# A change to a kernel

A Trainium2 kernel in raw Bass. Each change is traced through the code before it is run; then its result is given, and at the end why.

## The inputs

From the reference program:

~~~python
D_MODEL = 1024
BATCH = 1
SEQ = 1024
DEPTH = 1
D_MIX = D_MODEL
SSM_WIDTH = D_MIX // 2
SSM_GROUP = 16
SSM_GROUPS = SSM_WIDTH // SSM_GROUP
SSM_STATE = 64
MLA_HEADS = 4
QK_NOPE = 128
QK_ROPE = 64
QK_DIM = QK_NOPE + QK_ROPE
V_HEAD = 128
MLA_WIDTH = MLA_HEADS * V_HEAD
Q_LORA = 256
KV_LORA = 128
PLE_DIM = 256
ROPE_THETA = 10000.0
Q_BLOCK = 128
LN_EPS = 1e-5
RMS_EPS = 1e-6
DT_MIN = 1e-3
DT_MAX = 1e-1
MAX_POS_OFFSET = 4096
DEEPNORM_ALPHA = (2 * DEPTH) ** 0.25
DEEPNORM_BETA = (8 * DEPTH) ** -0.25
IN_SPLITS = (SSM_WIDTH, SSM_WIDTH, Q_LORA, KV_LORA, QK_ROPE, MLA_WIDTH)
D_IN = sum(IN_SPLITS)
IN_SPLIT_POINTS = tuple(int(v) for v in np.cumsum(IN_SPLITS)[:-1])
GRID_W = 64
HEAD_DIM = 64
N_HEADS_DIL = 8
N_HEADS_NA = 8
WIDTH_DIL = N_HEADS_DIL * HEAD_DIM
WIDTH_NA = N_HEADS_NA * HEAD_DIM
DIL_PATTERNS = ((128, 1), (512, 4), (2048, 16))
QUERY_BLOCK = 64
NA_ROWS_MAX = 8
NA_COLS = 16
T5_BUCKETS = 32
T5_MAX_DISTANCE = 1024
D_FF = 2816
CONV_WIDTH = 3
def setup_inputs(seed=0):
    out = dict(first_inputs(seed))
    for name, value in second_inputs(seed + 1).items():
        if name != "x":
            out[name + "_2"] = value
    return out
def setup_inputs(seed=0):
    import zlib
    import numpy as np
    out = dict(_drawn_inputs(seed))
    spreads = {}
    factors = {'a_re': 64.0,
     'a_im': 64.0,
     'log_dt': 64.0,
     'b_re': 64.0,
     'b_im': 64.0,
     'c_re': 64.0,
     'c_im': 64.0,
     'b_glu': 8.0,
     'q_norm_g': 8.0,
     'kv_norm_g': 8.0,
     'g_mix_2': 8.0,
     'g_ffn_2': 3.758,
     'conv_b_2': 8.0,
     'g_final_2': 2.704}
    for name, (base, spread) in spreads.items():
        noise = np.random.default_rng([zlib.crc32(name.encode()), seed]).standard_normal(out[name].shape)
        drawn = base * np.exp(spread * noise) if base else spread * noise
        out[name] = __import__('jax').numpy.asarray(drawn.astype(out[name].dtype))
    for name, factor in factors.items():
        out[name] = (out[name] * factor).astype(out[name].dtype)
    return out
~~~

## The kernel

This version passes the check below. Parts that the changes do not touch are left out, as marked.

~~~python
import math
from contextlib import ExitStack
import numpy as np
import concourse.bass as bass
from concourse import mybir
F32 = mybir.dt.float32
I32 = mybir.dt.int32
F32R = mybir.dt.float32r
ALU = mybir.AluOpType
ACT = mybir.ActivationFunctionType
P = 128
SEQ = 1024
D = 1024
FT = D // P
BANK = 512
PAGE = 1024
# ... lines 17 to 20 left out
MASKED = -1e30
GROUPS, GC, STATE = 32, 16, 64
PAIRS = GROUPS // 2
STEP = P // GC
# ... lines 25 to 27 left out
HEADS2, HD = 8, 64
N_UP = 22
# ... lines 30 to 43 left out
def program(nc, t, out):
    with ExitStack() as ctx:
        sems = {}
        def S(name):
            if name not in sems:
                sems[name] = ctx.enter_context(nc.semaphore(name))
            return sems[name]
        front = ctx.enter_context(nc.sbuf_tensor("front", [P, FRONT * PAGE], F32))
        back = ctx.enter_context(nc.sbuf_tensor("back", [P, (PAGES - FRONT) * PAGE], F32))
        pages_at = nc.sbuf_base - PAGES * PAGE * 4
        def cols(a, b, parts=P):
            if b <= FRONT * PAGE:
                return front[0:parts, a:b]
            return back[0:parts, a - FRONT * PAGE:b - FRONT * PAGE]
# ... lines 58 to 60 left out
        ps = ctx.enter_context(nc.psum_tensor("ps", [P, 8, BANK], F32))
        def sb(name, cols, dt=F32):
            return ctx.enter_context(nc.sbuf_tensor(f"sb_{name}", [P, cols], dt))
        def page(a, n=1, off=0):
            return cols(a * PAGE + off, (a + n) * PAGE + off)
        def pages(a, n):
            return page(a, n).rearrange("p (k t) -> p k t", k=n)
        def two(b):
            return ps[:, b:b + 2, :].rearrange("p a b -> p (a b)")
        vec = sb("vec", N_VEC)
        ident = sb("ident", P)
# ... lines 72 to 118 left out
        PP, PT_IN = pages(28, FT), pages(36, 2)
        X2, X2_SUM = pages(42, FT), page(15)
        def sm(x):
# ... lines 122 to 131 stand in the diff
        _pt = 36 * PAGE
        NPT = [[cols(_pt + 768 * k + 384 * i, _pt + 768 * k + 384 * (i + 1)) for i in range(2)] for k in range(2)]
        NB = cols(38 * PAGE, 41 * PAGE).rearrange("p (b i v r c) -> p b i v r c", b=2, i=2, v=2, r=16)
        COLM = cols(41 * PAGE, 41 * PAGE + 24)
        VTR = pages(16, 4)
        MRG, GT = pages(20, FT), pages(38, 4)
        ACTV, UPB = pages(12, N_UP), pages(38, 4)
# ... lines 139 to 142 left out
        HH, HL = rounded_pages("h_high", 4, FT), rounded_pages("h_low", 42, FT)
        WR = rounded_pages("w_parts", 34, 4)
        AR = rounded_pages("ffn_parts", 38, 4)
        x_spill = nc.dram_tensor("residual", (D, SEQ), F32, kind="Internal").ap()\
# ... lines 147 to 153 stand in the diff
                view[:, bass.ds(m, 1), :].rearrange("p k t -> p (k t)")
        def one(view, m):
            return view[:, m:m + 1] if isinstance(m, int) else view[:, bass.ds(m, 1)]
# ... lines 157 to 173 left out
        def attention_pe(pe, A, bufs, items, per_turn, turns):
            SBUF, PTB = bufs
            n, step, used = len(items), 0, 0
            for what in steps_of(items, per_turn, turns):
                if what is not None:
                    if used >= 2:
                        pe.wait_ge(S(f"{A}_scores_read"), used - 1)
                    pair = two(2 * (used % 2))
                    used += 1
                if isinstance(what, str):
                    x = int(what)
                    pe.wait_ge(S(f"{A}_out_read"), (x + 1) * per_turn)
                    for k in range(8):
                        mm = pe.transpose(pair[:, k * P:(k + 1) * P], turns[x][0][:, k, :], ident[:])
                    mm.then_inc(S(f"{A}_scores"), 1)
                    continue
                i = step
                step += 1
                if i < n:
                    for c0, c1, lhsT, rhs, st, sp_ in items[i][0]:
                        mm = pe.matmul(pair[:, c0:c1], lhsT, rhs, start=st, stop=sp_)
                    mm.then_inc(S(f"{A}_scores"), 1)
                j = i - LAG
                if 0 <= j < n:
                    w = items[j][2]
                    pe.wait_ge(S(f"{A}_exp"), j + 1)
                    if j >= 1:
                        pe.wait_ge(S(f"{A}_pt_dve"), j)
                        if odd_copies(items, j - 1):
                            pe.wait_ge(S(f"{A}_pt_act"), odd_copies(items, j - 1))
                    for k in range(w // P):
                        mm = pe.transpose(two(4)[:, turned_at(k)],
                                          SBUF[j % NSB][:, k * P:(k + 1) * P], ident[:])
                    mm.then_inc(S(f"{A}_turned"), 1)
                j = i - LAG - 1
                if 0 <= j < n:
                    w, values, d = items[j][2:5]
                    pe.wait_ge(S(f"{A}_pt_dve"), j + 1)
                    if odd_copies(items, j):
                        pe.wait_ge(S(f"{A}_pt_act"), odd_copies(items, j))
                    if j >= 2:
                        pe.wait_ge(S(f"{A}_out_read"), j - 1)
                    for k in range(w // P):
                        mm = pe.matmul(ps[:, 6 + j % 2, 0:d], PTB[j % 2][:, turned_at(k)], values(k),
                                       start=k == 0, stop=k == w // P - 1)
                    mm.then_inc(S(f"{A}_out"), 1)
# ... lines 220 to 265 left out
        def attention_act(act, A, bufs, items, scale):
            SBUF, PTB = bufs
            n = len(items)
            for i in range(n + LAG):
                if i < n:
                    w = items[i][2]
                    act.wait_ge(S(f"{A}_negmax"), i + 1)
                    if i >= 4:
                        act.wait_ge(S(f"{A}_recip"), i - 3)
                    act.activation(SBUF[i % NSB][:, 0:w], SBUF[i % NSB][:, 0:w], ACT.Exp,
                                   bias=stat[:, 4 + i % 4:5 + i % 4], scale=scale,
                                   accum_out=stat[:, 8 + i % 4:9 + i % 4]).then_inc(S(f"{A}_exp"), 1)
                j = i - LAG
                if 0 <= j < n:
                    w = items[j][2]
                    if w > P:
                        h = w // P // 2 * P
                        act.wait_ge(S(f"{A}_turned"), j + 1)
                        if j >= 2:
                            act.wait_ge(S(f"{A}_out"), j - 1)
                        act.activation(PTB[j % 2][:, BANK:BANK + h], two(4)[:, BANK:BANK + h], ACT.Copy)\
                            .then_inc(S(f"{A}_pt_act"), 1)
        def scores_used(items, per_turn, turns, i):
            return [w for w in steps_of(items, per_turn, turns) if w is not None].index(i) + 1
        NSB = 3
        BUFS_1 = ([page(20), page(21), page(22)], [page(47), page(23)])
        BUFS_2 = ([page(32), page(33), page(34)], [page(35), page(36)])
        def mla_items():
            items = []
            for h in range(MLA_HEADS):
                for qb in range(8):
                    w = (qb + 1) * P
                    q = slice(qb * P, (qb + 1) * P)
                    sc = []
                    for c0 in range(0, w, BANK):
                        c1 = min(w, c0 + BANK)
                        sc.append((c0, c1, QN[:, h, q], KN[:, h, c0:c1], True, False))
                        sc.append((c0, c1, QR[:, h, q], KROT[:, c0:c1], False, True))
                    items.append((sc, CM[:, SEQ - w:SEQ], w,
                                  lambda k, h=h: VT[:, k, h * P:(h + 1) * P], P,
# ... lines 306 to 324 stand in the diff
            return hp, m, 8 * first, min(m + 2, 8) - first
        NA_UNITS, TURN_LAG, OUT_LAG = 32, 2, 3
        def by_tile(x):
            return x.rearrange("p (r m c) -> p m r c", m=8, c=8)
        def na_pe(pe):
            for u in range(NA_UNITS + OUT_LAG):
                if u < NA_UNITS:
                    hp, m, c0, n = na_unit(u)
                    if u >= 2:
                        pe.wait_ge(S("na_scores_read"), 2 * (u - 1))
                    for i in range(2):
                        h = slice(64 * i, 64 * i + 64)
                        keys = K2[h, hp, :].rearrange("p (r c) -> p r c", c=64)[:, :, c0:c0 + 8 * n]
# ... lines 338 to 341 left out
                if 0 <= t < NA_UNITS:
                    n = na_unit(t)[3]
                    pe.wait_ge(S("na_norm"), t + 1)
                    for i in range(2):
                        if t >= 1:
                            pe.wait_ge(S("na_pt_dve" if i else "na_pt_act"), t)
                        for j in range(n):
                            at = 384 * i + j * P
# ... lines 350 to 352 left out
                if 0 <= o < NA_UNITS:
                    hp, m, c0, n = na_unit(o)
# ... lines 355 to 441 left out
        def tiles_to(N, k):
            names = list(NORMS)
            return sum(NORMS[x] for x in names[:names.index(N)]) + k
# ... lines 445 to 461 left out
        def norm_pe(pe, N, kts, src, ones_, centered, T, ready=None, parts=FT):
# ... lines 463 to 493 left out
        def norm_act(act, N, kts, src, dst, gain, bias, epscol, centered, T, then=None):
# ... lines 495 to 507 left out
                act.wait_ge(S("norm_scaled"), tiles_to(N, k + 1))
# ... lines 509 to 517 left out
        def norm_dve(dve, N, kts, src, dst, centered, T):
# ... lines 519 to 526 left out
            dve.reciprocal(T[2][:, 256:512], T[2][:, 256:512]).then_inc(S("norm_rstd"), 1)
            dve.wait_ge(S("norm_spread"), norms_to(N))
            for k in range(kts):
                dve.tensor_tensor(quarters(dst(k)), quarters(src(k)), SPREAD, ALU.mult).then_inc(S("norm_scaled"), 1)
        TEMPS_1 = (page(24), page(25), page(26))
        TEMPS_2 = (page(44), page(45), page(46))
        TEMPS_3 = (page(12), page(13), page(14))
        BLOCKS_WIN = 32
# ... lines 535 to 553 stand in the diff
                sp.dma_start(ring[:, b % RING, 0:cols], src).then_inc(S(f"w_landed{b % RING}"), 16)
            def loads(base, first, srcs):
                for j, (src, cols) in enumerate(srcs):
                    if not (isinstance(first, int) and first + j < RING):
                        sp.wait_ge(S("w_used"), first + (j - RING + 1))
                    load(base + j, None, src, cols)
            def tile_of(w, m):
                return (w[bass.ds(m, 1)].rearrange("a p n -> (a p) n"), w.shape[2])
# ... lines 562 to 573 left out
            def with_ada(base, w, m0, ada0, its):
                with sp.Fori(0, its) as i:
                    blocks_ = []
                    for j in range(4):
                        blocks_ += [tile_of(w, i * 4 + (m0 + j)), tile_of(t["w_ada"], i * 4 + (ada0 + j))]
                    loads(base, i * 8 + base, blocks_)
            with_ada(B_WOUT, t["w_out"], 0, 16, 2)
# ... lines 581 to 596 stand in the diff
                            name, count = slot_free(b0 + per + j)
                            sp.wait_ge(S(name), i * more[name] + (count - more[name]))
                            load(b0 + j, None, src, cols)
# ... lines 600 to 608 stand in the diff
                .then_inc(S("colm_landed"), 16)
            for hp in range(4):
                if hp >= 2:
                    sp.wait_ge(S("na_scores_read"), 16 * (hp - 1))
                for i in range(2):
                    for r in range(16):
                        first = min(max(r - 4, 0), 8)
                        src = bass.AP(t["rpb"].tensor, (15 * (2 * hp + i) + r - first) * P + 48, [[1, 8], [P, 8], [1, 24]])
                        sp.dma_start(NB[8 * r:8 * r + 8, hp % 2, i, 0, 8 - first:16 - first, :], src)\
                            .then_inc(S(f"na_bias{hp % 2}"), 16)
# ... lines 619 to 630 left out
        def _(pool):
# ... lines 632 to 652 left out
            pool.dma_start(CM[:, SEQ - P:SEQ], t["causal"]).then_inc(S("cm_landed"), 16)
            pool.wait_ge(S("norm_ready"), tiles_to("q_norm", 2))
            for half in range(2):
                pool.dma_start(page(46)[64 * half:64 * half + 64, :], KR[0:64, :]).then_inc(S("kr_landed"), 16)
                pool.dma_start(page(47)[64 * half:64 * half + 64, :], KR[64:128, :]).then_inc(S("kr_landed"), 16)
# ... lines 658 to 667 stand in the diff
                pool.tensor_tensor(WR[n % 2], raw, zero[:, 0:1].to_broadcast((P, PAGE)), ALU.add)\
                    .then_inc(S("w_high"), 1)
                pool.wait_ge(S("w_high"), i * more + (n + 1))
# ... lines 671 to 677 stand in the diff
                if its > 1:
                    with pool.Fori(1, its) as i:
                        for j in range(per):
                            if kinds[j] == "split":
# ... lines 682 to 705 stand in the diff
            split_stage(B_QK2, 8, 2)
            na_pool(pool)
            pool.wait_ge(S("na_out"), NA_UNITS)
# ... lines 709 to 714 left out
        def _(act):
# ... lines 716 to 830 left out
            def high(k, ready, count, src):
                act.wait_ge(S(ready), count)
                act.activation(HH[k], src[:, k, :], ACT.Copy).then_inc(S("h_high"), 1)
            act.wait_ge(S("gains_made"), 1)
            act.wait_ge(S("norm_ready"), tiles_to("ln_1", FT))
            act.dma_start(x_spill, X2).then_inc(S("x2_spilled"), 16)
# ... lines 837 to 851 stand in the diff
                    if m < 4 and A == "na":
# ... lines 853 to 875 stand in the diff
                    .then_inc(S("na_v_act"), 1)
            qk_tiles("na", 10, B_QK2)
            na_act(act)
            def merge_body(i):
                for j in range(4):
                    for half in range(2):
                        act.wait_ge(S("gate_tile"), i * 8 + (2 * j + half + 1))
# ... lines 883 to 933 left out
        def _(dve):
# ... lines 935 to 1154 left out
            dve.sem_inc(S("gains_made"), 1)
            norm_dve(dve, "rms_mix", FT, lambda k: X2[:, k, :], lambda k: HV[:, k, :], False, TEMPS_3)
            def low(base, src):
                for k in range(FT):
                    dve.wait_ge(S("h_high"), base + k + 1)
                    dve.tensor_tensor(HL[k], src(k), HH[k].bitcast(F32), ALU.subtract)\
                        .then_inc(S("h_split"), 1)
# ... lines 1162 to 1176 stand in the diff
                    .then_inc(S("na_v_dve"), 1)
            for m in range(8):
                dve.wait_ge(S("na_v_turned"), m + 1)
                dve.tensor_copy(V2[:, m, :], ps[:, 5 + m % 2, :]).then_inc(S("na_v_ready"), 1)
            na_dve(dve)
            dve.wait_ge(S("ada_read"), 12)
            tt(ada[:, 32:48], ada_raw[:, 32:48], VV("b_ada")[:, 32:48], ALU.add)
            link(dve.scalar_tensor_tensor(gains[:, 8:16], ada[:, 32:40], 1.0, VV("g_ffn"), ALU.add, ALU.mult))
            dve.sem_inc(S("gains_made"), 1)
# ... lines 1186 to 1244 left out
        def _(pe):
# ... lines 1246 to 1332 left out
            pe.wait_ge(S("norm_scaled"), tiles_to("kv_norm", 1))
# ... lines 1334 to 1349 left out
            pe.sem_inc(S("w_used"), 1)
# ... lines 1351 to 1359 left out
            pe.sem_inc(S("w_used"), 1)
# ... lines 1361 to 1369 left out
            pe.sem_inc(S("w_used"), 1)
            pe.wait_ge(S("yg_ready"), 4)
            pe.wait_ge(S("qr_free"), 2)
            for m in range(4):
# ... lines 1374 to 1376 left out
                mm = tile(2 * (m % 2), (B_GLU + m // 2) % RING, lambda k: YF[:, k, :], kts=4,
                          at=(m % 2) * P, step=2 * P)
# ... lines 1379 to 1381 left out
                    pe.sem_inc(S("w_used"), 1)
# ... lines 1383 to 1387 left out
            for m in range(8):
# ... lines 1389 to 1391 left out
                mm = tile(2 * (m % 2), (B_PP + m // 4) % RING, lambda k: PT_IN[:, k, :], kts=2,
                          at=(m % 4) * P, step=BANK)
# ... lines 1394 to 1396 left out
                    pe.sem_inc(S("w_used"), 1)
# ... lines 1398 to 1404 left out
            pe.wait_ge(S("ada_read"), 8)
            norm_pe(pe, "ln_1", FT, lambda k: X2_SUM, ones[:], True, TEMPS_3,
                    lambda k: pe.wait_ge(S("tile_added"), FT - 1), 1)
            norm_pe(pe, "rms_mix", FT, None, ones[:], False, TEMPS_3)
            pe.wait_ge(S("norm_scaled"), tiles_to("rms_mix", FT))
# ... lines 1410 to 1418 stand in the diff
                        pe.wait_ge(S("h_split"), waits + k + 1)
                    for n, (w_, x_) in enumerate(((0, HH), (0, HL), (2, HH))):
                        for nt in range(2):
                            mm = pe.matmul(ps[:, bank + nt, :], WR[slot + w_][:, k * P:(k + 1) * P],
                                           x_[k][:, nt * BANK:(nt + 1) * BANK],
                                           start=k == 0 and n == 0, stop=k == FT - 1 and n == 2)
# ... lines 1425 to 1465 stand in the diff
                                    at = k * BANK + j * P
                                    mm = pe.matmul(ps[:, 2 * j + nt, :], WR[n % 2 + w_][:, at:at + P],
                                                   x_[2 * b + k][:, nt * BANK:(nt + 1) * BANK],
                                                   start=b == 0 and k == 0 and m == 0,
                                                   stop=b == 3 and k == 1 and m == 2)
# ... lines 1471 to 1508 stand in the diff
            na_pe(pe)
            pe.wait_ge(S("na_out_read"), 8)
            def turns_of(b, i, per):
                return i * (per // RING) + b // RING
            def merge_body(i):
                first = isinstance(i, int) and i == 0
# ... lines 1515 to 1532 left out
            pe.sem_inc(S("raw_used"), 1)
            pe.wait_ge(S("gate_free"), 16)
            pe.wait_ge(S("gate_used"), 8)
            def wo2_body(i):
                first = isinstance(i, int) and i == 0
# ... lines 1538 to 1543 left out
                    tile3(2 * (j % 2), n % 2, None if start else "w_used", FT if start else None)\
# ... lines 1545 to 1549 left out
            pe.sem_inc(S("w_used"), 1)
            sum_pe(pe, "rms_ffn", TEMPS_5)
            pe.wait_ge(S("norm_scaled"), tiles_to("rms_ffn", FT))
# ... lines 1553 to 1561 left out
                        tile3(4 * j + 2 * half, n % 2, None if start else "w_used", 2 * FT if start else None)\
# ... lines 1563 to 1567 left out
            pe.sem_inc(S("w_used"), 1)
# ... lines 1569 to 1595 left out
    def cols(v):
        return v.reshape(-1, P).T
# ... lines 1598 to 1612 left out
    p_ = _np.arange(P)
# ... lines 1614 to 1675 left out
~~~

## The check

Each version is built for the chip and then run in the instruction-level simulator with its race detector on. The run must end, and the outputs must be finite and agree with the reference within bounds. A version can fail by a data race, a semaphore race, a deadlock, NaN or inf, wrong values, a read of memory that it has not written, or a refusal by the build. The simulator fills memory that was never written with NaN and refuses most reads of bytes that still belong to an earlier tile.

## Change 1, to the kernel above

~~~diff
--- before.py
+++ after.py
@@ -122,10 +122,14 @@
             return small[:, x * PAIRS:(x + 1) * PAIRS]
         x_dram = nc.dram_tensor("ssm_in_by_feature", (512, SEQ), F32, kind="Internal").ap()
         y_dram = nc.dram_tensor("ssm_out_by_feature", (512, SEQ), F32, kind="Internal").ap()
-        Q2, K2 = pages(12, 8), pages(20, 4)
+        K2 = pages(20, 4)
         V2 = page(24, 4).rearrange("p (k d) -> p k d", k=8)
         OAT = pages(28, 4)
-        TB = [cols(37 * PAGE, 37 * PAGE + 1920), cols(39 * PAGE, 39 * PAGE + 1920)]
+        DQ, DK, DVT = pages(28, 4), pages(24, 4), pages(38, 4)
+        DV = cols(12 * PAGE, 12 * PAGE + 19 * BANK).rearrange("p (s d) -> p s d", s=19)
+        DTAB = [32 * PAGE, 12 * PAGE + 19 * BANK]
+        DSC = [page(34 + k) for k in range(3)]
+        DPT, DPC = 37 * PAGE, 38 * PAGE
         QN2, ONT = pages(12, 4), pages(16, 4)
         NSC = [cols(32 * PAGE + 768 * k, 32 * PAGE + 768 * (k + 1)) for k in range(2)]
         NP = [cols(32 * PAGE + 768 * k, 32 * PAGE + 768 * (k + 1)) for k in range(2, 5)]
@@ -147,7 +151,7 @@
             .rearrange("(k p) t -> p k t", p=P)
         relb, gains, zero = sb("relb", 8), sb("gains", 16), sb("zero", 1)
         na_min, na_sum, na_inv = sb("na_min", 8), sb("na_sum", 8), sb("na_inv", 8)
-        dist_dram = nc.dram_tensor("bias_by_distance", (HEADS2, 2048), F32, kind="Internal").ap()
+        dist_dram = nc.dram_tensor("bias_by_distance", (HEADS2, 1024), F32, kind="Internal").ap()
         conv = vec[:, VEC["conv_w"][0]:VEC["conv_w"][0] + 8 * N_UP]
         def pg(view, m):
             return view[:, m, :] if isinstance(m, int) else \
@@ -306,19 +310,127 @@
                                   OBUF[h % 2][:, qb, :]))
             turns = [(OBUF[h % 2], GM[:, h, :], GM[:, h, :]) for h in range(MLA_HEADS)]
             return items, 8, turns
-        def out_pages(second_out):
-            return [p_.rearrange("p (k d) -> p k d", k=8) for p_ in (page(41), second_out)]
-        def dil_items():
-            obuf = out_pages(page(12))
-            items = []
-            for h in range(HEADS2):
-                for qb in range(8):
-                    sc = [(c, c + BANK, Q2[:, h, qb * P:(qb + 1) * P], K2[:, h // 2, c:c + BANK], True, True)
-                          for c in (0, BANK)]
-                    items.append((sc, TB[h % 2][:, P * qb:P * qb + SEQ][:, ::-1], SEQ,
-                                  lambda k, h=h: V2[:, k, h * HD:(h + 1) * HD], HD,
-                                  obuf[h // 2 % 2][:, qb, (h % 2) * HD:(h % 2) * HD + HD]))
-            return items, 16, [(obuf[x % 2], OAT[:, x, :], None) for x in range(4)]
+        DL_UNITS, DL_TURN, DL_OUT = 32, 2, 3
+        def dl_window(b):
+            return (0, (15, 16), 0) if b == 0 else (768, (17, 18), 128) if b == 7 else (P * b - 64, (7 + b, 8 + b), 64)
+        def two_ranges(a, step):
+            return cols(a, a + 2 * step).rearrange("p (i s) -> p i s", i=2)[:, :, 0:256]
+        def dl_turned(u, i):
+            near = DPT + 512 * (u % 2) + 256 * i
+            return two_ranges(near, DPC + 512 * (u % 8) + 256 * i - near)
+        def dl_pe(pe):
+            for u in range(DL_UNITS + DL_OUT):
+                if u < DL_UNITS:
+                    hp, b = divmod(u, 8)
+                    first = dl_window(b)[0]
+                    if u >= 2:
+                        pe.wait_ge(S("dil_scores_read"), 2 * (u - 1))
+                    for i in range(2):
+                        h = slice(64 * i, 64 * i + 64)
+                        pe.matmul(ps[:, 2 * (u % 2) + i, 0:256], DQ[h, hp, b * P:(b + 1) * P],
+                                  DK[h, hp, first:first + 256], start=True, stop=True)
+                    for r in range(4):
+                        for i in range(2):
+                            h = slice(64 * i, 64 * i + 64)
+                            at = b * P + 32 * r
+                            mm = pe.matmul(ps[32 * r:32 * r + 32, 2 * (u % 2) + i, 256:512], DQ[h, hp, at:at + 32],
+                                           DK[h, hp, :].rearrange("p (x r) -> p r x", r=4)[:, r, :],
+                                           start=True, stop=True)
+                    mm.then_inc(S("dil_scores"), 1)
+                t = u - DL_TURN
+                if 0 <= t < DL_UNITS:
+                    pe.wait_ge(S("dil_norm"), t + 1)
+                    for i in range(2):
+                        if t >= 1:
+                            pe.wait_ge(S("dil_pt_dve" if i else "dil_pt_act"), t)
+                        for j in range(4):
+                            at = BANK * i + j * P
+                            mm = pe.transpose(ps[:, 4 + i, j * P:(j + 1) * P], DSC[t % 3][:, at:at + P], ident[:])
+                        mm.then_inc(S("dil_turned"), 1)
+                o = u - DL_OUT
+                if 0 <= o < DL_UNITS:
+                    hp, b = divmod(o, 8)
+                    g = o // 4
+                    pe.wait_ge(S("dil_pt_act"), o + 1)
+                    pe.wait_ge(S("dil_pt_dve"), o + 1)
+                    if o % 4 == 0 and g >= 2:
+                        pe.wait_ge(S("dil_out_read"), g - 1)
+                    for j in range(2):
+                        for i in range(2):
+                            at = (2 * hp + i) * HD
+                            mm = pe.matmul(ps[64 * i:64 * i + 64, 6 + g % 2, b % 4 * P:(b % 4 + 1) * P],
+                                           DV[:, dl_window(b)[1][j], at:at + HD], dl_turned(o, i)[:, 0, j * P:(j + 1) * P],
+                                           start=o % 4 == 0 and j == 0, stop=False, skip_group_check=True)
+                    if o % 4 == 3:
+                        for r in range(4):
+                            for j in range(2):
+                                for i in range(2):
+                                    at = (2 * hp + i) * HD
+                                    y = ps[64 * i:64 * i + 64, 6 + g % 2, :].rearrange("p (b q) -> p b q", b=4)
+                                    x = cols(DPC + 2048 * (g % 2), DPC + 2048 * (g % 2) + 2048)\
+                                        .rearrange("p (b i q) -> p i b q", b=4, i=2)
+                                    q = slice(P * j + 32 * r, P * j + 32 * r + 32)
+                                    mm = pe.matmul(y[:, :, 32 * r:32 * r + 32], DV[:, 2 * r + j, at:at + HD], x[:, i, :, q],
+                                                   start=False, stop=r == 3 and j == 1, skip_group_check=True)
+                    mm.then_inc(S("dil_out"), 1)
+        def dl_dve(dve):
+            for u in range(DL_UNITS + DL_OUT):
+                if u < DL_UNITS:
+                    hp, b = divmod(u, 8)
+                    if b == 0:
+                        dve.wait_ge(S(f"dist_table{hp % 2}"), 64 * (hp // 2 + 1))
+                    dve.wait_ge(S("dil_scores"), u + 1)
+                    if u >= 3:
+                        dve.wait_ge(S("dil_turned"), 2 * (u - 2))
+                    for i in range(2):
+                        k = 2 * (u % 4) + i
+                        near = dl_window(b)[2]
+                        table = two_ranges(DTAB[hp % 2] + 864 * i + near, 384 + 32 * b - near)
+                        dve.tensor_tensor_reduce(DSC[u % 3][:, BANK * i:BANK * (i + 1)], ps[:, 2 * (u % 2) + i, :],
+                                                 table[:, :, ::-1], -1.0, 3e38, ALU.add, ALU.min, na_min[:, k:k + 1])\
+                            .then_inc(S("dil_scores_read"), 1)
+                t = u - DL_TURN
+                if 0 <= t < DL_UNITS:
+                    dve.wait_ge(S("dil_turned"), 2 * t + 2)
+                    if t >= 2:
+                        dve.wait_ge(S("dil_out"), t - 1)
+                    dve.tensor_copy(dl_turned(t, 1), ps[:, 5, :].rearrange("p (i s) -> p i s", i=2))\
+                        .then_inc(S("dil_pt_dve"), 1)
+                if u < DL_UNITS:
+                    k = 2 * (u % 4)
+                    dve.wait_ge(S("dil_exp"), 2 * u + 2)
+                    dve.reciprocal(na_inv[:, k:k + 2], na_sum[:, k:k + 2]).then_inc(S("dil_inv"), 1)
+        def dl_act(act):
+            for u in range(DL_UNITS + DL_OUT):
+                if u < DL_UNITS:
+                    for i in range(2):
+                        k = 2 * (u % 4) + i
+                        x = DSC[u % 3][:, BANK * i:BANK * (i + 1)]
+                        act.wait_ge(S("dil_scores_read"), 2 * u + i + 1)
+                        act.activation(x, x, ACT.Exp, bias=na_min[:, k:k + 1], scale=-1.0,
+                                       accum_out=na_sum[:, k:k + 1]).then_inc(S("dil_exp"), 1)
+                t = u - DL_TURN
+                if 0 <= t < DL_UNITS:
+                    act.wait_ge(S("dil_turned"), 2 * t + 1)
+                    if t >= 2:
+                        act.wait_ge(S("dil_out"), t - 1)
+                    act.activation(dl_turned(t, 0), ps[:, 4, :].rearrange("p (i s) -> p i s", i=2), ACT.Copy)\
+                        .then_inc(S("dil_pt_act"), 1)
+                o = u - DL_OUT
+                if o >= 0 and o % 4 == 3:
+                    hp, half = divmod(o // 4, 2)
+                    act.wait_ge(S("dil_out"), o + 1)
+                    act.activation(OAT[:, hp, BANK * half:BANK * (half + 1)].rearrange("p (b j r) -> p b r j", b=4, r=4),
+                                   ps[:, 6 + o // 4 % 2, :].rearrange("p (b r j) -> p b r j", b=4, r=4),
+                                   ACT.Copy).then_inc(S("dil_out_read"), 1)
+        def dl_pool(pool):
+            for u in range(DL_UNITS):
+                pool.wait_ge(S("dil_inv"), u + 1)
+                for i in range(2):
+                    k = 2 * (u % 4) + i
+                    x = DSC[u % 3][:, BANK * i:BANK * (i + 1)]
+                    ins = pool.tensor_scalar(x, x, na_inv[:, k:k + 1], 1.0, ALU.mult, ALU.mult)
+                ins.then_inc(S("dil_norm"), 1)
         def na_unit(u):
             hp, m = divmod(u, 8)
             first = max(m - 1, 0)
@@ -535,19 +647,19 @@
         B_UKV, B_UQ, B_GLU, B_PP = 32, 33, 35, 37
         B_WOUT = 39
         B_WPG = B_WOUT + 16
-        B_QK1 = B_WPG + 16
-        B_V1 = B_QK1 + 16
-        B_V2 = B_V1 + 4
+        B_V1 = B_WPG + 16
+        B_QK1 = B_V1 + 4
+        B_V2 = B_QK1 + 16
         B_QK2 = B_V2 + 4
         B_MERGE = B_QK2 + 16
         B_WOUT2 = B_MERGE + 24
         B_UP = B_WOUT2 + 8
         B_DOWN = B_UP + 2 * N_UP
-        KINDS = ["split", "raw"] * 8 + ["split"] * 8 + ["split", "raw"] * 8 + \
+        KINDS = (["split"] * 4 + ["split", "raw"] * 8) * 2 + \
             ["split", "split", "raw"] * 8 + ["split"] * (8 + 2 * N_UP + N_UP)
-        assert len(KINDS) == B_DOWN + N_UP - B_QK1
+        assert len(KINDS) == B_DOWN + N_UP - B_V1
         def nth(b):
-            return KINDS[:b - B_QK1].count(KINDS[b - B_QK1])
+            return KINDS[:b - B_V1].count(KINDS[b - B_V1])
         @block.sync
         def _(sp):
             def load(b, q, src, cols=PAGE):
@@ -581,16 +693,16 @@
             with_ada(B_WPG, t["w_pg"], 0, 24, 2)
             def slot_free(b):
                 o = b - RING
-                if o < B_QK1:
+                if o < B_V1:
                     return "w_used", o + 1
-                return ("w_split" if KINDS[o - B_QK1] == "split" else "raw_used"), nth(o) + 1
+                return ("w_split" if KINDS[o - B_V1] == "split" else "raw_used"), nth(o) + 1
             def stage(b0, per, its, srcs):
                 for j, (src, cols) in enumerate(srcs(0)):
                     name, count = slot_free(b0 + j)
                     sp.wait_ge(S(name), count)
                     load(b0 + j, None, src, cols)
                 if its > 1:
-                    kinds = KINDS[b0 - B_QK1:b0 - B_QK1 + per]
+                    kinds = KINDS[b0 - B_V1:b0 - B_V1 + per]
                     more = {"w_split": kinds.count("split"), "raw_used": kinds.count("raw")}
                     with sp.Fori(1, its) as i:
                         for j, (src, cols) in enumerate(srcs(i)):
@@ -600,9 +712,22 @@
             def qk_blocks(w, ada0):
                 return lambda i: [x for j in range(4) for x in (tile_of(w, i * 4 + j),
                                                                 tile_of(t["w_ada"], i * 4 + (ada0 + j)))]
+            stage(B_V1, 4, 1, lambda i: [tile_of(t["w_v_dil"], b) for b in range(4)])
+            def dist_tables(hp):
+                for i in range(2):
+                    at, a = (2 * hp + i) * 1024, DTAB[hp % 2] + 864 * i
+                    sp.dma_start(cols(a, a + 384), bass.AP(dist_dram.tensor, at, [[1, 4], [4, 32], [1, 384]]))\
+                        .then_inc(S(f"dist_table{hp % 2}"), 16)
+                    sp.dma_start(cols(a + 384, a + 864), bass.AP(dist_dram.tensor, at + 512, [[0, 4], [1, 32], [1, 480]]))\
+                        .then_inc(S(f"dist_table{hp % 2}"), 16)
+            sp.wait_ge(S("dist_in_dram"), 16)
+            dist_tables(0)
+            dist_tables(1)
             stage(B_QK1, 8, 2, qk_blocks(t["w_qk_dil"], 32))
-            stage(B_V1, 4, 1, lambda i: [tile_of(t["w_v_dil"], b) for b in range(4)])
             stage(B_V2, 4, 1, lambda i: [tile_of(t["w_v_na"], b) for b in range(4)])
+            for hp in range(2, 4):
+                sp.wait_ge(S("dil_scores_read"), 16 * (hp - 1))
+                dist_tables(hp)
             stage(B_QK2, 8, 2, qk_blocks(t["w_qk_na"], 40))
             sp.wait_ge(S("na_bias_empty"), 4)
             sp.dma_start(COLM, bass.AP(t["na_masks"].tensor, 8 * 704 + 40, [[0, 16], [704, 8], [1, 24]]))\
@@ -658,10 +783,10 @@
             pool.wait_ge(S("mla_out"), 32)
             pool.dma_start(PT_IN, t["pT"].rearrange("(k p) t -> p k t", p=P)).then_inc(S("p_landed"), 16)
             def split(b, i=0, per=0):
-                n, more = nth(b), KINDS[b - B_QK1:b - B_QK1 + per].count("split")
+                n, more = nth(b), KINDS[b - B_V1:b - B_V1 + per].count("split")
                 pool.wait_ge(S(f"w_landed{b % RING}"), i * (16 * per // RING) + 16 * (b // RING + 1))
                 if (n >= 2 or per) and b < B_DOWN + 2:
-                    pool.wait_ge(S("w_used"), i * more + (B_QK1 + n - 1))
+                    pool.wait_ge(S("w_used"), i * more + (B_V1 + n - 1))
                 elif b >= B_DOWN + 2:
                     pool.wait_ge(S("down_used"), 2 * (b - B_DOWN) - 2)
                 raw = ring[:, b % RING, :]
@@ -671,7 +796,7 @@
                 pool.tensor_tensor(WR[2 + n % 2], raw, WR[n % 2].bitcast(F32),
                                    ALU.subtract).then_inc(S("w_split"), 1)
             def split_stage(b0, per, its):
-                kinds = KINDS[b0 - B_QK1:b0 - B_QK1 + per]
+                kinds = KINDS[b0 - B_V1:b0 - B_V1 + per]
                 for j in range(per):
                     if kinds[j] == "split":
                         split(b0 + j)
@@ -682,24 +807,17 @@
                                 split(b0 + j, i, per)
             pool.memset(zero[:], 0.0).then_inc(S("relb_ones"), 1)
             pool.memset(relb[0:33, :], 1.0).then_inc(S("relb_ones"), 1)
+            pool.wait_ge(S("kr_landed"), 64)
+            pool.memset(page(22)[0:HEADS2, :], MASKED).then_inc(S("dist_masked"), 1)
             pool.wait_ge(S("relb_ones"), 2)
             pool.dma_start(relb[0:32, :], t["rel_bias"]).then_inc(S("relb_landed"), 16)
             pool.wait_ge(S("kr_landed"), 64)
             pool.wait_ge(S("mla_out_read"), 32)
             pool.dma_start(page(20, 2)[0:33, :], t["onehot"]).then_inc(S("onehot_landed"), 16)
-            pool.wait_ge(S("norm_scaled"), tiles_to("rms_mix", FT))
-            pool.memset(page(12, 8), 0.0).then_inc(S("dil_q_zero"), 1)
+            split_stage(B_V1, 4, 1)
             split_stage(B_QK1, 8, 2)
-            split_stage(B_V1, 4, 1)
-            pool.wait_ge(S("dil_v_tiles"), 8)
-            pool.wait_ge(S("dist_in_dram"), 16)
-            for h in range(HEADS2):
-                if h >= 2:
-                    pool.wait_ge(S("dil_scores_read"), scores_used(*dil_items(), 8 * (h - 2) + 7))
-                pool.dma_start(TB[h % 2], bass.AP(dist_dram.tensor, h * 2048, [[1, P], [1, 1920]]))\
-                    .then_inc(S(f"dist_table{h % 2}"), 16)
-            pool.wait_ge(S("dil_scores_read"), 64 + 4)
-            pool.wait_ge(S("dil_out_read"), 64)
+            dl_pool(pool)
+            pool.wait_ge(S("dil_out_read"), 8)
             for k in range(4):
                 pool.memset(NB[:, k // 2, k % 2, 0], MASKED).then_inc(S("na_bias_empty"), 1)
             split_stage(B_V2, 4, 1)
@@ -837,15 +955,20 @@
             norm_act(act, "rms_mix", FT, lambda k: X2[:, k, :], lambda k: HV[:, k, :],
                      lambda k: gains[:, k:k + 1], lambda k: ada[:, k:k + 1], 1, False, TEMPS_3,
                      lambda k: high(k, "norm_ready", tiles_to("rms_mix", k + 1), HV))
-            for x in range(4):
-                act.wait_ge(S("dist_tile"), x + 1)
-                act.activation(page(22, 2)[0:HEADS2, x * BANK:(x + 1) * BANK], ps[0:HEADS2, 4 + x, :],
-                               ACT.Copy).then_inc(S("dist_free"), 1)
-            act.wait_ge(S("dist_free"), 4)
-            act.dma_start(dist_dram, page(22, 2)[0:HEADS2, :]).then_inc(S("dist_in_dram"), 16)
+            act.wait_ge(S("dist_masked"), 1)
+            act.wait_ge(S("dist_tile"), 1)
+            far = ps[0:HEADS2, 4:8, :].rearrange("p b (x f) -> p b x f", f=4)[:, :, :, 3]
+            near = page(22)[0:HEADS2, 0:512]
+            every4 = page(22)[0:HEADS2, 512:1024]
+            act.activation(near[:, 191:256], ps[0:HEADS2, 5, 447:512], ACT.Copy).then_inc(S("dist_free"), 1)
+            act.activation(near[:, 256:320], ps[0:HEADS2, 6, 0:64], ACT.Copy).then_inc(S("dist_free"), 1)
+            act.activation(every4.rearrange("p (b x) -> p b x", b=4)[:, 0], far[:, 0], ACT.Copy).then_inc(S("dist_free"), 1)
+            act.activation(every4[:, 128:239], far[:, 1, 0:111], ACT.Copy).then_inc(S("dist_free"), 1)
+            act.activation(every4[:, 272:384], far[:, 2, 16:128], ACT.Copy).then_inc(S("dist_free"), 1)
+            act.activation(every4[:, 384:512], far[:, 3], ACT.Copy).then_inc(S("dist_free"), 1)
+            act.wait_ge(S("dist_free"), 6)
+            act.dma_start(dist_dram, page(22)[0:HEADS2, :]).then_inc(S("dist_in_dram"), 16)
             def qk_tiles(A, group, base):
-                if A == "dil":
-                    act.wait_ge(S("dil_q_zero"), 1)
                 for m in range(8):
                     act.wait_ge(S(f"{A}_qk_tile"), m + 1)
                     src = two(2 * (m % 2))
@@ -853,23 +976,19 @@
                         act.activation(QN2[:, m, :].rearrange("p (m r c) -> p m r c", m=8, c=8), by_tile(src),
                                        ACT.Copy, scale=HD ** -0.5).then_inc(S("na_qk_free"), 1)
                     elif m < 4:
-                        for i in range(2):
-                            h = slice(64 * i, 64 * i + 64)
-                            ins = act.activation(Q2[h, 2 * m + i, :], src[h, :], ACT.Copy, scale=HD ** -0.5)
-                        ins.then_inc(S(f"{A}_qk_free"), 1)
+                        act.activation(DQ[:, m, :].rearrange("p (b r j) -> p b r j", b=8, r=4),
+                                       src.rearrange("p (b j r) -> p b r j", b=8, r=4),
+                                       ACT.Copy, scale=HD ** -0.5).then_inc(S("dil_qk_free"), 1)
                     else:
-                        if A == "dil" and m == 6:
-                            act.wait_ge(S("dist_in_dram"), 16)
-                        act.activation(K2[:, m - 4, :], src, ACT.Copy).then_inc(S(f"{A}_qk_free"), 1)
+                        keys = K2 if A == "na" else DK
+                        act.activation(keys[:, m - 4, :], src, ACT.Copy).then_inc(S(f"{A}_qk_free"), 1)
                     if m % 4 == 3:
                         ada_read(group + m // 4, base + 8 * (m // 4) + 7)
-            def v_tiles(A):
-                act.wait_ge(S(f"{A}_v_tiles"), 8)
-                for k in range(4):
-                    act.activation(V2[:, k, :], ps[:, k, :], ACT.Copy).then_inc(S(f"{A}_v_act"), 1)
+            for j in range(2):
+                act.wait_ge(S("dil_v_tiles"), j + 1)
+                act.activation(DVT[:, j, :], two(2 * j), ACT.Copy).then_inc(S("dil_v_act"), 1)
             qk_tiles("dil", 8, B_QK1)
-            v_tiles("dil")
-            attention_act(act, "dil", BUFS_2, dil_items()[0], 1.0)
+            dl_act(act)
             for j in range(2):
                 act.wait_ge(S("na_v_tiles"), j + 1)
                 act.activation(VTR[:, j, :].rearrange("p (m r c) -> p m r c", m=8, c=8), by_tile(two(2 * j)), ACT.Copy)\
@@ -1162,15 +1281,13 @@
             dve.wait_ge(S("x2_spilled"), 16)
             dve.wait_ge(S("norm_scaled"), tiles_to("rms_mix", FT))
             low(0, lambda k: HV[:, k, :])
-            def v_tiles(A):
-                dve.wait_ge(S(f"{A}_v_tiles"), 8)
-                for k in range(4, 8):
-                    dve.tensor_copy(V2[:, k, :], ps[:, k, :]).then_inc(S(f"{A}_v_dve"), 1)
-            def dil_table(i):
-                if i % 8 == 0:
-                    dve.wait_ge(S(f"dist_table{i // 8 % 2}"), 16 * (i // 16 + 1))
-            v_tiles("dil")
-            attention_dve(dve, "dil", BUFS_2, *dil_items(), 1.0, dil_table)
+            for j in range(2, 4):
+                dve.wait_ge(S("dil_v_tiles"), j + 1)
+                dve.tensor_copy(DVT[:, j, :], two(2 * j)).then_inc(S("dil_v_dve"), 1)
+            for s in range(19):
+                dve.wait_ge(S("dil_v_turned"), s + 1)
+                dve.tensor_copy(DV[:, s, :], ps[:, 5 + s % 3, :]).then_inc(S("dil_v_ready"), 1)
+            dl_dve(dve)
             for j in range(2, 4):
                 dve.wait_ge(S("na_v_tiles"), j + 1)
                 dve.tensor_copy(VTR[:, j, :].rearrange("p (m r c) -> p m r c", m=8, c=8), by_tile(two(2 * j)))\
@@ -1410,9 +1527,10 @@
             pe.wait_ge(S("relb_landed"), 16)
             pe.wait_ge(S("onehot_landed"), 16)
             for x in range(4):
-                pe.matmul(ps[0:HEADS2, 4 + x, :], relb[0:33, :], page(20, 2)[0:33, x * BANK:(x + 1) * BANK],
-                          start=True, stop=True).then_inc(S("dist_tile"), 1)
-            pe.wait_ge(S("dist_free"), 4)
+                mm = pe.matmul(ps[0:HEADS2, 4 + x, :], relb[0:33, :], page(20, 2)[0:33, x * BANK:(x + 1) * BANK],
+                               start=True, stop=True)
+            mm.then_inc(S("dist_tile"), 1)
+            pe.wait_ge(S("dist_free"), 6)
             def tile3(bank, slot, give_back=None, waits=None):
                 for k in range(FT):
                     if waits is not None:
@@ -1425,41 +1543,52 @@
                             if give_back and k == 0 and n == 0 and nt == 0:
                                 mm.then_inc(S(give_back), 1)
                 return mm
-            def qk_tiles(A, i, base, group, waits):
+            def values_turned(A, s):
+                if A == "na":
+                    src, bank = lambda j: VTR[:, j, s * P:(s + 1) * P], 5 + s % 2
+                else:
+                    bank = 5 + s % 3
+                    if s < 8:
+                        src = lambda j: DVT[:, j, :].rearrange("p (i x r) -> p r i x", i=2, r=4)[:, s // 2, s % 2, :]
+                    else:
+                        first = P * (s - 7) - 64 if s < 15 else (0, 1, 6, 7)[s - 15] * P
+                        src = lambda j: DVT[:, j, first:first + P]
+                for j in range(4):
+                    mm = pe.transpose(ps[:, bank, j * P:(j + 1) * P], src(j), ident[:])
+                mm.then_inc(S(f"{A}_v_turned"), 1)
+            def qk_tiles(A, i, base, group):
+                sets, banks = (8, 2) if A == "na" else (19, 3)
                 for j in range(4):
                     b = base + 8 * i + 2 * j
                     n = nth(b)
                     pe.wait_ge(S("w_split"), n + 1)
                     if 4 * i + j >= 2:
                         pe.wait_ge(S(f"{A}_qk_free"), 4 * i + j - 1)
-                    elif A == "na":
-                        pe.wait_ge(S("na_v_act"), j + 1)
-                    tile3(2 * (j % 2), n % 2, waits=waits if j == 0 else None)\
-                        .then_inc(S(f"{A}_qk_tile"), 1)
+                    else:
+                        pe.wait_ge(S(f"{A}_v_act"), j + 1)
+                    tile3(2 * (j % 2), n % 2).then_inc(S(f"{A}_qk_tile"), 1)
                     block_landed(b + 1)
                     if j == 0:
                         pe.wait_ge(S("ada_read"), group)
-                        if A == "na":
-                            pe.wait_ge(S("na_v_dve"), 2)
+                        pe.wait_ge(S(f"{A}_v_dve"), 2)
                     for k in range(FT):
                         mm = pe.matmul(ps[:, 4, j:j + 1], ring[:, (b + 1) % RING, k * P:(k + 1) * P],
                                        csilu[:, k:k + 1], start=k == 0, stop=k == FT - 1)
                         if k in (0, FT - 1):
                             mm.then_inc(S("w_used" if k == 0 else "raw_used"), 1)
-                    if A == "na":
-                        m = 4 * i + j
-                        pe.wait_ge(S("na_v_act"), 2)
-                        if m >= 2:
-                            pe.wait_ge(S("na_v_ready"), m - 1)
-                        for j4 in range(4):
-                            mm = pe.transpose(ps[:, 5 + m % 2, j4 * P:(j4 + 1) * P], VTR[:, j4, m * P:(m + 1) * P],
-                                              ident[:])
-                        mm.then_inc(S("na_v_turned"), 1)
-            def na_values():
+                    m = 4 * i + j
+                    pe.wait_ge(S(f"{A}_v_act"), 2)
+                    for s in range(sets * m // 8, sets * (m + 1) // 8):
+                        if s >= banks:
+                            pe.wait_ge(S(f"{A}_v_ready"), s - banks + 1)
+                        values_turned(A, s)
+            def values(A, base):
                 for b in range(4):
-                    n = nth(B_V2 + b)
+                    n = nth(base + b)
                     pe.wait_ge(S("w_split"), n + 1)
                     for k in range(2):
+                        if A == "dil":
+                            pe.wait_ge(S("h_split"), 2 * b + k + 1)
                         for j in range(4):
                             for m, (w_, x_) in enumerate(((0, HH), (0, HL), (2, HH))):
                                 for nt in range(2):
@@ -1471,38 +1600,20 @@
                                     if b > 0 and k == 0 and j == 0 and m == 0 and nt == 0:
                                         mm.then_inc(S("w_used"), 1)
                             if b == 3 and k == 1:
-                                mm.then_inc(S("na_v_tiles"), 1)
-                pe.wait_ge(S("na_v_tiles"), 4)
+                                mm.then_inc(S(f"{A}_v_tiles"), 1)
+                pe.wait_ge(S(f"{A}_v_tiles"), 4)
                 pe.sem_inc(S("w_used"), 1)
-            def qkv(A, base_qk, base_v, group):
-                qk_tiles(A, 0, base_qk, group, 0 if A == "dil" else None)
-                qk_tiles(A, 1, base_qk, group + 1, None)
-                pe.wait_ge(S(f"{A}_qk_free"), 8)
-                pe.wait_ge(S("ada_read"), group + 2)
-                for b in range(4):
-                    n = nth(base_v + b)
-                    pe.wait_ge(S("w_split"), n + 1)
-                    for kt in range(8):
-                        for k in range(2):
-                            for m, (w_, x_) in enumerate(((0, HH), (0, HL), (2, HH))):
-                                mm = pe.matmul(ps[:, kt, :], x_[2 * b + k][:, kt * P:(kt + 1) * P],
-                                               WR[n % 2 + w_][:, k * BANK:(k + 1) * BANK],
-                                               start=b == 0 and k == 0 and m == 0,
-                                               stop=b == 3 and k == 1 and m == 2)
-                                if b > 0 and kt == 0 and k == 0 and m == 0:
-                                    mm.then_inc(S("w_used"), 1)
-                        if b == 3:
-                            mm.then_inc(S(f"{A}_v_tiles"), 1)
-                pe.wait_ge(S(f"{A}_v_act"), 4)
-                pe.wait_ge(S(f"{A}_v_dve"), 4)
-                pe.sem_inc(S("w_used"), 1)
-            qkv("dil", B_QK1, B_V1, 8)
-            attention_pe(pe, "dil", BUFS_2, *dil_items())
-            pe.wait_ge(S("dil_scores_read"), 64 + 4)
-            pe.wait_ge(S("dil_out_read"), 64)
-            na_values()
-            qk_tiles("na", 0, B_QK2, 10, None)
-            qk_tiles("na", 1, B_QK2, 11, None)
+            values("dil", B_V1)
+            qk_tiles("dil", 0, B_QK1, 8)
+            qk_tiles("dil", 1, B_QK1, 9)
+            pe.wait_ge(S("dil_qk_free"), 8)
+            pe.wait_ge(S("ada_read"), 10)
+            pe.wait_ge(S("dil_v_ready"), 19)
+            dl_pe(pe)
+            pe.wait_ge(S("dil_out_read"), 8)
+            values("na", B_V2)
+            qk_tiles("na", 0, B_QK2, 10)
+            qk_tiles("na", 1, B_QK2, 11)
             pe.wait_ge(S("na_qk_free"), 8)
             pe.wait_ge(S("ada_read"), 12)
             pe.wait_ge(S("na_v_ready"), 8)
~~~

### Trace

1. The hunks, in order.
- Layout: Q2 and TB go. DQ = pages 28-31 (also OAT), DK = 24-27, DVT = 38-41, DV = columns 12288-22016, DTAB at 32768 and 22016, DSC = 34-36, DPT = page 37, DPC = 38-41.
- `dist_dram` shrinks to 8 x 1024.
- `dil_items` is replaced by `dl_pe`, `dl_dve`, `dl_act` and `dl_pool`.
- Block order becomes V1, QK1, V2, QK2, with KINDS, nth and slot_free rebased.
- SP loads V1 first, then the tables through `dist_table0/1`, then QK1 and V2, then tables 2 and 3.
- Pool memsets page 22, splits V1 then QK1, and runs `dl_pool`. The `norm_scaled` wait and the page 12-19 memset go.
- ACT makes two compact distance tables and moves DQ, DK and half of DVT. DVE moves the rest and 19 value sets. PE computes values before queries and keys.

2. Tables. Bank 5 column 447 is distance 959-1023 = -64, stored at 191, so centre 255 holds distance 0. Every fourth entry is 4x+3, so distance 4(x-255). Kept are x = 0..238 and 272..511, with 239..271 left MASKED. ACT makes six increments and PE waits for 6. Partition 32r+j of the near table starts at r+4j, and its last element is 3+124+383 = 510 < 512. The far one ends at 31+479 = 510. In block 1, near = 64 gives index q+64+255-c, and distance q-(c-64)+255 is the same number. Block 7 reaches 128+255 = 383. The values agree.

3. Is a table overwritten early? Tables(2) wait for `dil_scores_read` 16, which is units 0-7; tables(3) wait for 32. DVE waits for 64, then 128, on each semaphore, four DMAs of 16 each time. Only full counts are used. DTAB[1] covers page 22, whose DMA out is finished at `dist_in_dram` 16, and the onehot of pages 20-21 was read before `dist_tile`.

4. Unit loops. At u=0 PE writes banks 0 and 1; at u=2 it waits for scores_read 2. DVE at u=3 reuses DSC[0] after `dil_turned` 2, i.e. unit 0. At t=8, DPC slot 0 is rewritten after `dil_out` 7, and its far reader ran at o=3. At u=34, t=32 is skipped and o=31 closes group 7, giving `dil_out_read` 8. Banks 4 and 5 are rewritten only after `dil_pt_act` / `dil_pt_dve` t. No cycle: PE's turn of unit u-2 needs DVE's reciprocal of iteration u-2, already past.

5. PSUM flags. Bank 6+g%2 gets start at o%4==0, j==0, once for partitions 0-63 and once for 64-127. The PSUM page of the Trainium skill says this clears the bits of the whole bank over the quadrants written, so later blocks' disjoint columns overwrite first and add after, and the far matmuls add. In the scores, the near product is complete before a far start clears its bits, and data stays. Row groups i=0 and i=1 go to different banks.

6. OAT over DQ: group g writes the half of page 28+hp holding exactly the four query blocks whose scores precede its `dil_out`. The (b r j) permutation is undone by the output view.

7. Values. `dil_v_turned` cycles banks 5-7 and waits for `dil_v_ready` s-2; 19 sets are made, 19 awaited. DVT is dead at `dil_v_ready` 19, so DPC may take its pages. `values` waits for h_split 2b+k+1, so HV is read out before DK or DQ is written.

8. Split counters. w_used is 71 before V1; n=2 waits for 72, given by block 1's first matmul. After V1 it is 75, and n=5 waits for 75; n=6 waits for 76, given in the first ada product. These hold.

9. What did the removed Pool line `pool.wait_ge(S("norm_scaled"), tiles_to("rms_mix", FT))` order? Apart from the memset, it held back the first split. The splits write WR: n=0 takes pages 34 and 36, n=1 takes pages 35 and 37. The declarations put `PP, PT_IN = pages(28, FT), pages(36, 2)` on the same bytes: PP tile 6 is page 34, PP tile 7 is page 35.

10. Which wait remains? Pool now passes kr_landed, relb_ones and mla_out_read 32, then `split(B_V1)`. For n<2 there is no w_used wait in `split`, only w_landed. Block 71's load waits for `"w_used", o + 1` with o = 71-RING. With RING = 4 (its definition is left out, so this is an example) o = 67 = B_WPG+12, the weight of w_pg tile 6. For n=1, block 72 waits for w_used 69, the ada block before tile 7's weight (69). A larger RING makes both waits earlier.

11. Does that cover PT_IN? Its PE readers are the B_PP tiles, before w_pg on PE, so w_used 68 closes pages 36-37.

12. Does it cover PP? PP is produced from blocks 37-38 and has to stay until it is combined with a later tile. The consumer's lines are left out, but block order and the eight-tile w_pg projection point to the w_pg stage, on ACT or DVE. w_used is PE's count and carries nothing about another engine's read of PP[6]; for n=1 it precedes even the matmuls of tile 7. Pool can therefore write page 35 while PP[7] is still needed. Before, the rms_mix wait followed ln_1 and every added tile. No other printed Pool wait supplies this.

13. The remaining places. The new Pool memset of page 22 follows mla_out 32, when BUFS_1 is finished. The two_ranges views reach 45.75 pages at u=7; FRONT is left out. `tensor_tensor_reduce` mixes a [P,2,256] table with flat 512-column operands; element counts agree, and nothing settles whether the builder objects. DSC over WR is safe: the next split follows `dil_out_read` 8.

14. Weighing. The attention arithmetic and its semaphores hold. The removed wait leaves Pool's first two splits (pages 34-35) unordered against the last readers of PP, and this is met before any dilated work. A race detector would report it; wrong values would come second. The remaining doubt is the unseen consumer of PP. The forecast is a data race.

Verdict before the run: it fails with a data race (chance of passing: 30 in 100).

### Result

The version failed with a data race.

~~~text
RaceCondition: Single-core race (core 0)
WRITE(w_parts_0_65) without proper synchronization with prior op READ(back) which is DVE instruction #536, but this WRITE is only synchronized with DVE instructions through #525.
Prior Instruction I-4095 : DVE TensorTensor wait:S[pg_free]>=7 out=[dt.float32@back_set+12288:[[38912, 128], [1, 1024]]] in=[dt.float32@back_set+12288:[[38912, 128], [1, 1024]], dt.float32@back_set+22528:[[38912, 128], [1, 1024]]] op=AluOpType.mult  update:S[dve_chain]++1
Current Instruction I-852 :  PL TensorTensor wait:S[w_landed3]>=288 out=[dt.float32r@w_parts_0_65_set:[[1024, 128], [1, 1024]]] in=[dt.float32@front_set+3072:[[12288, 128], [1, 1024]], dt.float32@sb_zero_set:[[1, 128], [0, 1024]]] op=AluOpType.add  update:S[w_high]++1
~~~

## Trying a fix

Steps 9 to 12 found this. The write by Pool instruction I-852 is `split(B_V1)`'s first result, `WR[0]` on page 34, after `w_landed3` 288. The unfinished read, DVE #536 (`back_set+22528`), is `PP` tile 6; Pool is synchronized only through #525. The removed `norm_scaled` wait must return before the splits.

~~~diff
--- before.py
+++ after.py
@@ -815,4 +815,5 @@
             pool.wait_ge(S("mla_out_read"), 32)
             pool.dma_start(page(20, 2)[0:33, :], t["onehot"]).then_inc(S("onehot_landed"), 16)
+            pool.wait_ge(S("norm_scaled"), tiles_to("rms_mix", FT))
             split_stage(B_V1, 4, 1)
             split_stage(B_QK1, 8, 2)
~~~

DVE raises the last `rms_mix` count after its projection products, so every `WR` write then follows the `PP` reads. The `relb` and `onehot` DMAs and the page 22 memset stay ahead of the wait, so PE and ACT can still build the distance table, and no cycle appears. The remaining risk is what the first fault hid: the mixed shapes in `tensor_tensor_reduce`, the table arithmetic and races in the new unit loops. A pass is likelier than not. Chance of passing: 76 in 100.

The patched version passed the check.

The run confirms that `norm_scaled` orders the splits behind the `PP` reads; the patched version was not run on a chip. It cures the fault with more order than the reported pair needs. "must return" is too strong: any wait ordered after the last `PP` read would do. "unfinished read" misreads "without proper synchronization". That DVE's products precede the `rms_mix` count rests on left-out lines.

## Why change 1 failed

The architecture page of the Trainium skill gives the rule: engines run in parallel, and unsynchronised access to the same memory is a real hazard. A write through a second view of a page therefore has to be ordered after the last read through the first. Before the change, the wait printed just before the memset of pages 12-19 protected the `PP` pages as well. On a chip, Pool could overwrite a `PP` tile before DVE has read it.

The trace in hindsight. Steps 9, 10 and 12 decided it, and they hold: the removed wait, the missing `w_used` wait for n<2, and PP under WR. Step 10 took RING = 4 as an example; block 71 = 4·17+3 on `w_landed3` at 16·18 = 288 agrees with it. Step 12 inferred PP's consumer from left-out lines; the message shows it on DVE, on tile 6. Its stress on page 35 and PP[7] is the same hazard at n=1, while the message names n=0. Step 7's statement about HV rests on a placement not printed. The row strides give 12 pages in `front` and 38 in `back`, so the 45.75-page view of step 13 stays inside `back`. Its doubt over `tensor_tensor_reduce` with the [P,2,256] table is settled by the patched version, which keeps it and passes.

To carry over. When a change removes a wait, list every later access on that engine that the wait also held back, and check the pages those accesses share with other views. A count given by PE covers a DVE read only where the count is ordered after that read, as when PE has first waited for a count that follows the read.
